# A change to a kernel

A Trainium2 kernel in raw Bass. Each change is traced through the code before it is run; then its result is given, and at the end why.

## The inputs

From the reference program:

~~~python
D_MODEL = 1024
BATCH = 1
SEQ = 1024
DEPTH = 1
DEC_BATCH = 8
DEC_SEQ = 8
PAST_LEN = 1024
PAGE_SIZE = 128
N_META = 16
HEAD_DIM = 64
N_HEADS_A = 8
N_HEADS_B = 8
N_IDX_HEADS = 8
IDX_DIM = 64
TOP_K_MAX = 256
Q_BLOCK = 128
ROPE_THETA = 10000.0
D_FF = 2816
CONV_W = 3
RMS_EPS = 1e-6
WIDTH_A = N_HEADS_A * HEAD_DIM
WIDTH_B = N_HEADS_B * HEAD_DIM
SPLIT_SIZES = (WIDTH_A, WIDTH_A, WIDTH_A, N_IDX_HEADS * IDX_DIM, IDX_DIM, N_IDX_HEADS,
               WIDTH_B, WIDTH_B, WIDTH_B, D_MODEL, D_MODEL)
IN_WIDTH = sum(SPLIT_SIZES)
kernel_name = 'hybrid_dsa_stickbreaking_convffn_step'
_drawn_inputs = setup_inputs
def setup_inputs(seed: int = 0) -> dict:
    key = jax.random.key(seed)
    ks = jax.random.split(key, 24)
    n_pages = PAST_LEN // PAGE_SIZE
    n_phys = (DEC_BATCH * n_pages * 5) // 4
    nrm = lambda k, shape, scale: jax.random.normal(k, shape, jnp.float32) * scale
    page_table = jax.random.permutation(ks[8], n_phys)[:DEC_BATCH * n_pages]
    page_table = page_table.reshape(DEC_BATCH, n_pages).astype(jnp.int32)
    return {
        'x_prompt': nrm(ks[0], (BATCH, SEQ, D_MODEL), 1.0),
        'x_sample': nrm(ks[1], (DEC_BATCH, DEC_SEQ, D_MODEL), 1.0),
        'cache_k_a': nrm(ks[2], (DEPTH, n_phys, PAGE_SIZE, N_HEADS_A, HEAD_DIM), 1.0),
        'cache_v_a': nrm(ks[3], (DEPTH, n_phys, PAGE_SIZE, N_HEADS_A, HEAD_DIM), 1.0),
        'cache_k_idx': nrm(ks[4], (DEPTH, n_phys, PAGE_SIZE, IDX_DIM), 1.0),
        'cache_k_b': nrm(ks[5], (DEPTH, n_phys, PAGE_SIZE, N_HEADS_B, HEAD_DIM), 1.0),
        'cache_v_b': nrm(ks[6], (DEPTH, n_phys, PAGE_SIZE, N_HEADS_B, HEAD_DIM), 1.0),
        'state_conv': nrm(ks[7], (DEPTH, DEC_BATCH, CONV_W - 1, D_FF), 1.0),
        'page_table': page_table,
        'meta_tokens': nrm(ks[9], (N_META, D_MODEL), 1.0),
        'g_attn': 1.0 + nrm(ks[10], (DEPTH, D_MODEL), 0.02),
        'w_in': nrm(ks[11], (DEPTH, D_MODEL, IN_WIDTH), D_MODEL ** -0.5),
        'w_branch_a': nrm(ks[12], (DEPTH, WIDTH_A, D_MODEL), WIDTH_A ** -0.5),
        'w_branch_b': nrm(ks[13], (DEPTH, WIDTH_B, D_MODEL), WIDTH_B ** -0.5),
        'w_o': nrm(ks[14], (DEPTH, D_MODEL, D_MODEL), D_MODEL ** -0.5),
        'g_ffn': 1.0 + nrm(ks[15], (DEPTH, D_MODEL), 0.02),
        'w_up': nrm(ks[16], (DEPTH, D_MODEL, 2 * D_FF), D_MODEL ** -0.5),
        'conv_w': nrm(ks[17], (DEPTH, CONV_W, D_FF), CONV_W ** -0.5),
        'conv_b': nrm(ks[18], (DEPTH, D_FF), 0.02),
        'w_down': nrm(ks[19], (DEPTH, D_FF, D_MODEL), D_FF ** -0.5),
        'g_final': 1.0 + nrm(ks[20], (D_MODEL,), 0.02),
    }
def setup_inputs(seed=0):
    import zlib
    import numpy as np
    out = dict(_drawn_inputs(seed))
    spreads = {}
    factors = {'g_attn': 2.88, 'g_ffn': 2.851, 'conv_b': 5.402, 'g_final': 2.923}
    for name, (base, spread) in spreads.items():
        noise = np.random.default_rng([zlib.crc32(name.encode()), seed]).standard_normal(out[name].shape)
        drawn = base * np.exp(spread * noise) if base else spread * noise
        out[name] = jnp.asarray(drawn.astype(out[name].dtype))
    for name, factor in factors.items():
        out[name] = (out[name] * factor).astype(out[name].dtype)
    return out
~~~

## The kernel

This version passes the check below. Parts that the changes do not touch are left out, as marked.

~~~python
from contextlib import ExitStack, contextmanager
import numpy as np
import concourse.bass as bass
import concourse.mybir as mybir
F32 = mybir.dt.float32
F32R = mybir.dt.float32r
BF16 = mybir.dt.bfloat16
I32 = mybir.dt.int32
ALU = mybir.AluOpType
ACT = mybir.ActivationFunctionType
AX = mybir.AxisListType
P = 128
D = 1024
KC = D // P
META = 16
SEQ = 1024
NP_ROWS = META + SEQ
NB, NQ = 8, 8
# ... lines 19 to 29 left out
NT = (NP_ROWS + P - 1) // P
ROWS = NT * P
TAIL = NP_ROWS - (NT - 1) * P
S_AT = 64
S_ROW = (NT - 1) * P + S_AT
PACKED = NP_ROWS + NB * NQ
# ... lines 36 to 39 left out
O_KB, O_VB, O_GA, O_GB = O_QB + WB, O_QB + 2 * WB, O_QB + 3 * WB, O_QB + 3 * WB + D
IN_W = O_GB + D
# ... lines 42 to 45 left out
    def __init__(self, sem, n=0):
        self.sem, self.n = sem, n
    def up(self, k=1):
        self.n += k
        return self.n
def tile_rows(t):
    return P if t < NT - 1 else TAIL
def key_width(t):
    return min((t + 1) * P, NP_ROWS)
def packed(tiles):
    at, places = 0, {}
    for t in tiles:
        places[t] = at
        at += key_width(t)
# ... lines 60 to 66 stand in the diff
        return nc.alloc_semaphore(f"{tag}_{name}")
    square = sb("square", [P, D])
    gain = sb("gain", [P, D])
    var = sb("var", [P, NT])
    root = sb("root", [P, NT])
    r0 = sb("r0", [P, NT])
    r1 = sb("r1", [P, NT])
# ... lines 74 to 130 stand in the diff
                dve.wait_ge(newton, n + 2)
                dve.tensor_tensor(r1[:, a:b], r0[:, a:b], r0[:, a:b], ALU.mult).then_inc(newton, 1)
                dve.wait_ge(newton, n + 3)
                dve.scalar_tensor_tensor(root[:, a:b], r1[:, a:b], -0.5, var[:, a:b], ALU.mult,
                                         ALU.mult).then_inc(newton, 1)
                dve.wait_ge(newton, n + 4)
                dve.scalar_tensor_tensor(rstd[:, a:b], root[:, a:b], 1.5, r0[:, a:b], ALU.add,
                                         ALU.mult).then_inc(newton, 1)
                dve.wait_ge(newton, n + 5)
            dve.wait_ge(gain_in, 16)
            for t in range(NT + 1):
                for g, (first, _) in enumerate(GROUPS):
                    if t == first:
                        invert_root(g)
                if t < NT:
                    if t >= 2:
                        dve.wait_ge(turns, t - 1)
                    dve.scalar_tensor_tensor(xn[:, t % 2, :], x_all[:, t, :], rstd[:, t:t + 1], gain[:], ALU.mult,
                                             ALU.mult).then_inc(normed, 1)
                if t >= 1:
# ... lines 151 to 162 stand in the diff
                    pe.wait_ge(lo_out, t - 1)
                for c in range(KC):
                    ins = pe.transpose(turned[t % 2][:, c, :], xn[:, t % 2, c * P:(c + 1) * P],
                                       ident[:])
                ins.then_inc(turns, 1)
INDEX_PAIR = [(O_QI, 320, 320), (O_QI + 320, 264, 256)]
HEAD_PAIRS = [[(O_QA, 512, 512), (O_VA, 512, 0)], [(O_KA, 512, 512), (O_QB, 512, 0)]]
PLAIN0, PLAIN_PAIRS = O_KB, 3
def projections(nc, ctx, tag, w_in, cos, sin, hi, lo, w_raw, raw_in, done, proj, head, plain_pairs, behind, selection, load_ahead, load_between=None):
    def sb(name, shape, dt=F32):
        return ctx.enter_context(nc.sbuf_tensor(f"{tag}_{name}", shape, dt))
    def sem(name):
        return nc.alloc_semaphore(f"{tag}_{name}")
# ... lines 176 to 209 left out
    with nc.Block() as block:
# ... lines 211 to 240 left out
        def _(act):
# ... lines 242 to 248 left out
            def body(k, two, following):
                for s in range(2):
                    width, turned = two[s][1:]
                    for t in range(NT):
                        v = NT * s + t
                        if not turned:
# ... lines 255 to 257 left out
                            act.activation(staged[v % RING][:, 0:width], acc[v % RING][:, 0:width],
                                           ACT.Copy).then_inc(evacuated[v % RING], 1)
# ... lines 260 to 319 left out
        def _(pe):
            def body(k, two, following):
                for s in range(2):
                    width = two[s][1]
                    pe.wait_ge(lo_made, 2 * k + s + 1)
                    for t in range(NT):
                        v = NT * s + t
                        if not (is_first(k) and v < RING):
                            pe.wait_ge(evacuated[v % RING], 3 * k + v // RING)
                        at = slice(t * P, (t + 1) * P)
                        out = acc[v % RING][:, 0:width]
                        for c in range(KC):
                            pe.matmul(out, hi[:, c, at], w_hi[s][:, c, 0:width], start=c == 0, stop=False)
                            pe.matmul(out, hi[:, c, at], w_lo[s][:, c, 0:width], start=False, stop=False)
                            ins = pe.matmul(out, lo[:, c, at], w_hi[s][:, c, 0:width], start=False, stop=c == KC - 1)
                        ins.then_inc(products, 1)
            pairs(pe, body)
class Steps:
    def __init__(self, sem, per, unit=1):
        self.sem, self.per, self.unit = sem, per, unit
# ... lines 340 to 348 left out
    for (steps, _, _), value in zip(waits, values):
# ... lines 350 to 367 left out
        at = (2 * u + s) * PAGES + j
# ... lines 369 to 371 left out
class PromptRows:
    def __init__(self, nc, ctx, proj):
        def sb(name, shape):
            return ctx.enter_context(nc.sbuf_tensor(f"pi_{name}", shape, F32))
        self.tiled = proj.rearrange("(t p) n -> p t n", p=P)
        self.q, self.k, self.w = sb("q_rows", [P, NT, P]), sb("k_rows", [P, NT, 2, HD]), sb("w_in_rows", [P, NT, HEADS])
        self.keys_in, self.weights_in, self.rows_in = (nc.alloc_semaphore(f"pi_{n}")
# ... lines 379 to 384 left out
    def load_queries(self, sp, i):
        sp.dma_start(self.q[:], self.tiled[:, :, bass.ds(O_QI + P * i, P)]).then_inc(self.rows_in, 16)
def sample_index(nc, ctx, proj, loads, rows, sel16, later, ident, scores_out):
    def sb(name, shape, dt=F32):
        return ctx.enter_context(nc.sbuf_tensor(f"si_{name}", shape, dt))
    def sem(name):
        return nc.alloc_semaphore(f"si_{name}")
# ... lines 392 to 401 left out
    turned = [ctx.enter_context(nc.psum_tensor(f"si_turned{i}", [P, 512], F32)) for i in range(3)]
    dots = [ctx.enter_context(nc.psum_tensor(f"si_dots{i}", [P, 512], F32)) for i in range(NC)]
    sums = [ctx.enter_context(nc.psum_tensor(f"si_sums{i}", [2 * NQ, 512], F32)) for i in range(2)]
    rows_in, weights_in, padded, stored = sem("rows_in"), sem("weights_in"), sem("padded"), sem("stored")
    weights_set, turns, turned_out, dotted, relued, summed, sums_out = (
        sem(x) for x in ("weights_set", "turns", "turned_out", "dotted", "relued", "summed", "sums_out"))
# ... lines 408 to 412 left out
    with nc.Block() as block:
        @block.sync
        def _(sp):
            for h in range(HEADS):
                for s in range(2):
                    with nc.allow_non_contiguous_dma(reason="32 numbers"):
                        sp.dma_start(w_rows[s * HQ + h * NQ:s * HQ + (h + 1) * NQ, :],
                                     sample_rows[:, O_WI + h:O_WI + h + 1]
                                     .rearrange("(u s q) a -> s q (u a)", s=2, q=NQ)[s]).then_inc(weights_in, 16)
            rows.load(sp)
            for n in range(6 * PAGES, NB * PAGES):
                loads.load(sp, n)
            sp.wait_ge(padded, NU)
            for u in range(NU):
                sp.wait_ge(sums_out, NC * (u + 1))
                sp.dma_start(scores_out[2 * NQ * u:2 * NQ * (u + 1), :], total[u][:]).then_inc(stored, 16)
            sp.wait_ge(stored, 16 * NU)
        @block.gpsimd
        def _(pool):
            for u in range(NU):
                pool.memset(total[u][:, SK:NP_ROWS], LEAST).then_inc(padded, 1)
        @block.tensor
        def _(pe):
            def turn(u):
# ... lines 437 to 442 left out
                if u == 0:
                    pe.wait_ge(rows_in, ROWS_IN)
                pe.transpose(turned[2][:, 0:NQ], new_keys[:, 2 * u:2 * u + 2, :].rearrange("p s d -> p (s d)"),
                             ident[0:NQ, 0:NQ])
                pe.transpose(turned[2][:, P:P + HQ], q_rows[:, 2 * u:2 * u + 2, :].rearrange("p s d -> p (s d)"),
                             ident[0:HQ, 0:HQ]).then_inc(turns, 1)
# ... lines 449 to 477 left out
        def _(act):
            for h in range(HEADS):
                act.dma_start(q_rows[h * NQ:(h + 1) * NQ, :, :], sample_rows[:, O_QI + h * HD:O_QI + (h + 1) * HD]
                              .rearrange("(s q) d -> q s d", q=NQ)).then_inc(rows_in, 16)
            act.dma_start(new_keys[:], sample_rows[:, O_KI:O_KI + HD]
                          .rearrange("(s q) d -> q s d", q=NQ)).then_inc(rows_in, 16)
            def empty(u):
# ... lines 485 to 490 left out
                act.activation(q_t[u % 2][:], turned[2][:, P:P + HQ], ACT.Copy, scale=HD ** -0.5).then_inc(turned_out, 1)
# ... lines 492 to 506 left out
        def _(dve):
            dve.wait_ge(weights_in, WEIGHTS_IN)
            for u in range(NU):
                ins = dve.tensor_scalar(weigh[u][:], sel16[:], w_rows[:, u:u + 1], HEADS ** -0.5, ALU.mult, ALU.mult)
            ins.then_inc(weights_set, 1)
            for u in range(NU):
                for c, (a, n) in enumerate(CH):
                    v = NC * u + c
                    dve.wait_ge(summed, v + 1)
                    if c < NC - 1:
                        dve.tensor_copy(total[u][:, a:a + n], sums[v % 2][:, 0:n]).then_inc(sums_out, 1)
                    else:
                        dve.tensor_copy(total[u][:, a:PAST], sums[v % 2][:, 0:PAST - a])
                        dve.tensor_tensor(total[u][:, PAST:SK], sums[v % 2][:, PAST - a:n], later[:],
                                          ALU.add).then_inc(sums_out, 1)
FULL_T = 2
INDEX_TILES = list(range(FULL_T, NT))
SCORE_AT, SCORES_W = packed(INDEX_TILES)
def prompt_index(nc, ctx, rows, sample_scores, ident, scores):
    def sb(name, shape, dt=F32):
        return ctx.enter_context(nc.sbuf_tensor(f"pi_{name}", shape, dt))
    def sem(name):
        return nc.alloc_semaphore(f"pi_{name}")
# ... lines 530 to 533 left out
    GROUPS = [(0, 4), (4, 4), (8, 1)]
# ... lines 535 to 539 left out
    turned = [ctx.enter_context(nc.psum_tensor(f"pi_turned{i}", [P, 4, P], F32)) for i in range(2)]
    dots = [ctx.enter_context(nc.psum_tensor(f"pi_dots{i}", [P, 512], F32)) for i in range(RING)]
    keys_in, weights_in, rows_in = rows.keys_in, rows.weights_in, rows.rows_in
# ... lines 543 to 545 left out
    turns = Steps(sem("turns"), len(GROUPS))
    q_out = Steps(sem("q_out"), len(GROUPS))
# ... lines 548 to 550 left out
    with nc.Block() as block:
        @block.sync
        def _(sp):
            for i in range(1, PAIRS):
                sp.wait_ge(turns.sem, turns.at(i, -1))
                rows.load_queries(sp, i)
            sp.wait_ge(zeroed, 1)
            sp.dma_start(scores[S_AT:P, SCORE_AT[NT - 1]:SCORES_W], sample_scores).then_inc(samples_in, 16)
            sp.wait_ge(samples_in, 16)
        @block.gpsimd
        def _(pool):
            pool.memset(scores[:], 0.0).then_inc(zeroed, 1)
            pool.wait_ge(added.sem, added.at(PAIRS - 1, NU - 1))
            for t in INDEX_TILES:
                r = tile_rows(t)
                at = scores[0:r, SCORE_AT[t] + t * P:SCORE_AT[t] + t * P + r]
                ins = pool.affine_select(out=at, in_=at, compare_op=ALU.is_ge, fill=LEAST, base=0,
                                         pattern=[[-1, r]], channel_multiplier=1)
            ins.then_inc(selected, 1)
            pool.wait_ge(selected, 1)
        @block.tensor
        def _(pe):
# ... lines 573 to 580 left out
            pe.wait_ge(keys_out, len(GROUPS))
            with pe.Fori(0, PAIRS) as i:
                pe.wait_ge(rows_in, 16 * i + 16)
                for g, (t0, n) in enumerate(GROUPS):
                    pe.wait_ge(q_out.sem, q_out.at(i, last_user(g, 2, len(GROUPS))))
# ... lines 586 to 596 left out
        def _(act):
            for x in (q_out, relued):
                x.credit(act)
            for g, (t0, n) in enumerate(GROUPS):
                act.wait_ge(keys_turned, g + 1)
                act.activation(k_t[:, t0 * P:(t0 + n) * P], dots[g][:, 0:n * P], ACT.Copy).then_inc(keys_out, 1)
            with act.Fori(0, PAIRS) as i:
                act.wait_ge(dotted.sem, dotted.at(i, -1))
                for g, (t0, n) in enumerate(GROUPS):
                    act.wait_ge(turns.sem, turns.at(i, g))
                    act.activation(q_t[:, t0 * P:(t0 + n) * P], turned[g % 2][:, 0:n, :], ACT.Copy,
                                   scale=HD ** -0.5).then_inc(q_out.sem, 1)
                for c, (u, hh, t, a, n) in enumerate(DOTS):
                    act.wait_ge(dotted.sem, dotted.at(i, c))
                    if a == 0:
                        act.wait_ge(added.sem, added.at(i, last_user(u, NR, NU)))
                    r = tile_rows(t)
                    act.activation(relu[u % NR][0:r, a:a + n], dots[c % RING][0:r, 0:n],
                                   ACT.Relu).then_inc(relued.sem, 1)
        @block.vector
        def _(dve):
            added.credit(dve)
            dve.wait_ge(weights_in, 16)
            dve.tensor_scalar(w_rows[:], w_in_rows[:], HEADS ** -0.5, None, ALU.mult).then_inc(scaled, 1)
            dve.wait_ge(scaled, 1)
            dve.wait_ge(zeroed, 1)
            last = [max(c for c, d in enumerate(DOTS) if d[0] == u) for u in range(NU)]
            with dve.Fori(0, PAIRS) as i:
                for u, (t, hh) in enumerate(UNITS):
                    r, w = tile_rows(t), key_width(t)
                    dve.wait_ge(relued.sem, relued.at(i, last[u]))
                    dve.wait_ge(added.sem, added.at(i, u - 1 if hh else u + 1 - NU))
                    total = scores[0:r, SCORE_AT[t]:SCORE_AT[t] + w]
                    dve.scalar_tensor_tensor(total, relu[u % NR][0:r, 0:w], w_rows[0:r, t, bass.ds(2 * i + hh, 1)],
                                             total, ALU.mult, ALU.add).then_inc(added.sem, 1)
class Bisection:
# ... lines 633 to 636 left out
    def __init__(self, nc, ctx, scores):
        n = len(INDEX_TILES)
        self.flags = ctx.enter_context(nc.sbuf_tensor("bi_flags", [P, SCORES_W], BF16))
        def sb(name, dt=F32):
            return ctx.enter_context(nc.sbuf_tensor(f"bi_{name}", [P, n], dt))
# ... lines 642 to 695 left out
class Selection:
# ... lines 697 to 699 left out
    def __init__(self, nc, ctx, search, spare):
# ... lines 701 to 703 left out
        self.low_half, self.high_half, self.carry = (
            ctx.enter_context(nc.sbuf_tensor(f"tk_{n}", [P, len(INDEX_TILES)], I32))
            for n in ("low_half", "high_half", "carry"))
        self.halves, self.ended, self.causal = (nc.alloc_semaphore(f"tk_{n}") for n in ("halves", "ended", "causal"))
    def place_first(self, nc, ctx):
        self.first = ctx.enter_context(nc.sbuf_tensor("tk_first", [P, FULL_T, FULL_T * P], BF16))
# ... lines 710 to 742 left out
        ins = self.search.count_tile(dve, j, ALU.is_le)
# ... lines 744 to 776 left out
def stick(nc, ctx, proj, ident, q_rows, k_rows, qk_in, selection, sample_mask, load_ahead, out_t):
    def sb(name, shape, dt=F32):
        return ctx.enter_context(nc.sbuf_tensor(f"st_{name}", shape, dt))
    def sem(name):
        return nc.alloc_semaphore(f"st_{name}")
# ... lines 782 to 801 left out
    O_GROUPS = [(0, 4), (4, 8), (8, NT)]
# ... lines 803 to 812 left out
    turned = [ctx.enter_context(nc.psum_tensor(f"st_turned{b}", [P, 4, P], F32)) for b in range(NTB)]
# ... lines 814 to 818 left out
        sem(x) for x in ("made", "taken", "scanned", "weighed", "turns", "turns_out", "used", "o_out"))
# ... lines 820 to 822 left out
    with nc.Block() as block:
# ... lines 824 to 847 left out
        def _(pool):
            pool.memset(forbidden[:], 0.0).then_inc(mask_made, 1)
            pool.wait_ge(mask_made, 1)
            pool.affine_select(out=forbidden[:], in_=forbidden[:], compare_op=ALU.is_gt, fill=NEG, base=0,
                               pattern=[[-1, P]], channel_multiplier=1).then_inc(mask_made, 1)
            pool.tensor_copy(spread_one[:], ident[:]).then_inc(mask_made, 1)
            selection.allow_all(pool)
            for g in range(NG):
                r, w = tile_rows(g % NT), key_width(g % NT)
                for hh in range(2):
                    pool.wait_ge(scanned, 2 * g + hh + 1)
                    x = prob[g % R][hh][0:r, 0:w - 1]
                    pool.tensor_tensor(x, x, rest[g % R][hh][0:r, 1:w], ALU.mult).then_inc(weighed, 1)
        @block.tensor
        def _(pe):
# ... lines 863 to 904 left out
            def use(g):
# ... lines 906 to 911 left out
                first, last = O_GROUPS[group_of[t]]
# ... lines 913 to 980 left out
        def _(dve):
            def evacuate(i, k):
                first, last = O_GROUPS[k]
# ... lines 984 to 1001 left out
def sparse(nc, ctx, proj, ident, q_rows, k_rows, rows_in, selection, out_t, loads):
    def sb(name, shape, dt=F32):
        return ctx.enter_context(nc.sbuf_tensor(f"sp_{name}", shape, dt))
    def sem(name):
        return nc.alloc_semaphore(f"sp_{name}")
# ... lines 1007 to 1022 left out
    turned = [ctx.enter_context(nc.psum_tensor(f"sp_turned{b}", [P, 4, P], F32)) for b in range(NTB)]
# ... lines 1024 to 1042 left out
    with nc.Block() as block:
        @block.sync
        def _(sp):
            stored.credit(sp)
            def load_rows(i):
# ... lines 1048 to 1206 left out
class SampleLoads:
# ... lines 1208 to 1214 left out
    def __init__(self, nc, ctx, proj, caches, pages, sample_mask):
        def sb(name, shape, dt=F32):
            return ctx.enter_context(nc.sbuf_tensor(f"sa_{name}", shape, dt, side="right"))
        def sem(name):
            return nc.alloc_semaphore(f"sa_{name}")
# ... lines 1220 to 1228 left out
        self.numbers_in, self.rows_in, self.masks_in = sem("numbers_in"), sem("rows_in"), sem("masks_in")
# ... lines 1230 to 1233 left out
    def load_rows(self, sp, b):
# ... lines 1235 to 1262 left out
def sample_attn(nc, ctx, loads, own2, spread, mine, strict, forbid, ident, out_ts, next_weights, next_place, next_in):
    def sb(name, shape, dt=F32):
        return ctx.enter_context(nc.sbuf_tensor(f"sa_{name}", shape, dt))
    def sem(name):
        return nc.alloc_semaphore(f"sa_{name}")
# ... lines 1268 to 1272 left out
    rows_in, masks_in, keys_in, values_in = loads.rows_in, loads.masks_in, loads.keys_in, loads.values_in
# ... lines 1274 to 1286 left out
    turned = [ctx.enter_context(nc.psum_tensor(f"sa_turned{k}", [P, 512], F32)) for k in range(2)]
# ... lines 1288 to 1308 left out
    with nc.Block() as block:
# ... lines 1310 to 1338 left out
        def _(pool):
            for s in range(2):
                for b in range(2):
                    pool.memset(q_t[b][s][:], 0.0)
                ins = pool.memset(prob_t[s][:], 0.0)
            ins.then_inc(zeroed, 1)
            pool.wait_ge(rows_in, loads.ROWS_IN)
            for b in range(2):
                for i in range(NB // 2):
                    ins = pool.tensor_tensor(q_wide[b][:, i, :, :], q_rows[b][:, i:i + 1, :].to_broadcast([P, 2, HD]),
                                             own2[:, :, None].to_broadcast([P, 2, HD]), ALU.mult)
                ins.then_inc(widened, 1)
            for u in range(NU):
                b = u % 2
                pool.wait_ge(powered, u + 1)
                if u:
                    pool.wait_ge(new_turned, u)
                pool.tensor_tensor(prob_new[:], prob[b][:, None, PAST:SK].to_broadcast([P, NB, NQ]),
                                   mine[:, u // 2, :, None].to_broadcast([P, NB, NQ]), ALU.mult).then_inc(new_spread, 1)
# ... lines 1358 to 1546 left out
        def _(dve):
# ... lines 1548 to 1582 left out
            def subtract(u):
# ... lines 1584 to 1590 left out
            def keep_own(u):
# ... lines 1592 to 1594 left out
                of = z[u % 2][:, 0, 0:P].rearrange("p (a d) -> p a d", a=2)
# ... lines 1596 to 1630 left out
def merge(nc, ctx, proj, out_ts, w_in, hi, lo, x_all, ident, w_o, w_o_in):
    def sb(name, shape, dt=F32):
        return ctx.enter_context(nc.sbuf_tensor(f"me_{name}", shape, dt))
    def sem(name):
        return nc.alloc_semaphore(f"me_{name}")
# ... lines 1636 to 1640 left out
    turned = ctx.enter_context(nc.psum_tensor("me_turned", [P, KC, P], F32))
# ... lines 1642 to 1646 left out
    turns, hi_out, lo_out = sem("turns"), sem("hi_out"), sem("lo_out")
    def o_raw(t):
        return x_all[:, (t - 1) % NT, :].rearrange("p (a n) -> p a n", a=2 * PAIRS)
    with nc.Block() as block:
# ... lines 1651 to 1678 left out
        def _(pool):
            pool.wait_ge(w_lo_made, NT - 1)
            pool.memset(o_raw(NT - 1)[:, :, TAIL:S_AT], 0.0).then_inc(cleared, 1)
        @block.tensor
        def _(pe):
            def turn(t):
                pe.wait_ge(merged, t + 1)
                if t:
                    pe.wait_ge(lo_out, t)
# ... lines 1688 to 1711 left out
        def _(act):
            def split_o(t):
# ... lines 1714 to 1718 left out
                act.activation(o_hi[t % 2][:], o_raw(t), ACT.Copy).then_inc(o_hi_made, 1)
# ... lines 1720 to 1723 left out
            for c in range(2 * PAIRS):
                act.wait_ge(w_in[c], 16)
                act.activation(w_hi[:, c, :], x_all[:, c, :], ACT.Copy).then_inc(w_hi_made, 1)
# ... lines 1727 to 1729 left out
            for t in range(NT):
# ... lines 1731 to 1733 left out
                act.activation(hi[:, :, t * P:(t + 1) * P], turned[:], ACT.Copy).then_inc(hi_out, 1)
# ... lines 1735 to 1737 left out
        def _(dve):
            def split_o(t):
# ... lines 1740 to 1742 left out
                dve.tensor_tensor(o_lo[t % 2][:], o_raw(t), o_hi[t % 2][:].bitcast(F32),
                                  ALU.subtract).then_inc(o_lo_made, 1)
            split_o(0)
            for c in range(2 * PAIRS):
                dve.wait_ge(w_hi_made, c + 1)
                dve.tensor_tensor(w_lo[:, c, :], x_all[:, c, :], w_hi[:, c, :].bitcast(F32),
                                  ALU.subtract).then_inc(w_lo_made, 1)
            split_o(1)
            for t in range(NT):
# ... lines 1752 to 1761 left out
                dve.wait_ge(hi_out, t + 1)
                at = slice(t * P, (t + 1) * P)
                dve.tensor_tensor(lo[:, :, at], turned[:], hi[:, :, at].bitcast(F32), ALU.subtract).then_inc(lo_out, 1)
def output_norm(nc, ctx, load_rows, w_in, gamma, ident, hi, lo, x_all, load_up):
    def sb(name, shape, dt=F32):
        return ctx.enter_context(nc.sbuf_tensor(f"wo_{name}", shape, dt))
    def sem(name):
        return nc.alloc_semaphore(f"wo_{name}")
    RING, LAG = 3, 2
    w_hi, w_lo = sb("w_hi", [P, KC, D], F32R), sb("w_lo", [P, KC, D], F32R)
    square, gain = sb("square", [P, D]), sb("gain", [P, D])
    xn = [sb(f"xn{b}", [P, D]) for b in range(2)]
    sums, var, root, r0, r1, rstd = (sb(n, [P, NT]) for n in ("sums", "var", "root", "r0", "r1", "rstd"))
    acc = [ctx.enter_context(nc.psum_tensor(f"wo_acc{b}", [P, 2, 512], F32)) for b in range(RING)]
    turned = ctx.enter_context(nc.psum_tensor("wo_turned", [P, KC, P], F32))
    x_in = [sem(f"x_in{t}") for t in range(NT)]
    gain_in = sem("gain_in")
    hi_made, lo_made, products, added, squared = (sem("hi_made"), sem("lo_made"), sem("products"), sem("added"),
                                                  sem("squared"))
    newton, rooted, normed, turns, hi_out, lo_out = (sem("newton"), sem("rooted"), sem("normed"), sem("turns"),
                                                     sem("hi_out"), sem("lo_out"))
    def places(t):
        if t == NT - 1:
            return [(slice(t * P, t * P + TAIL), slice(0, TAIL)), (slice(NP_ROWS, PACKED), slice(S_AT, P))]
        return [(slice(t * P, (t + 1) * P), slice(0, P))]
    with nc.Block() as block:
        @block.sync
        def _(sp):
            sp.dma_start(gain[:], gamma.to_broadcast([P, D])).then_inc(gain_in, 16)
            sp.dma_start(x_all[:, NT - 1, :], load_rows[NT - 1]).then_inc(x_in[NT - 1], 16)
            for t in range(KC):
                sp.wait_ge(lo_made, t + 1)
                sp.dma_start(x_all[:, t, :], load_rows[t]).then_inc(x_in[t], 16)
            load_up(sp, 0)
        @block.scalar
        def _(act):
            def take_hi(t):
# ... lines 1799 to 1801 left out
                ins.then_inc(hi_out, 1)
            for c in range(KC):
                act.wait_ge(w_in[c], 16)
                act.activation(w_hi[:, c, :], x_all[:, c, :], ACT.Copy).then_inc(hi_made, 1)
            for t in range(NT):
                act.wait_ge(added, t + 1)
                if t:
                    act.wait_ge(squared, t)
                act.activation(square[:], x_all[:, t, :], ACT.Square, accum_out=sums[:, t:t + 1]).then_inc(squared, 1)
                act.wait_ge(newton, 5 * t + 1)
                act.activation(root[:, t:t + 1], var[:, t:t + 1], ACT.Sqrt).then_inc(rooted, 1)
# ... lines 1813 to 1817 left out
        def _(pe):
            def turn(t):
                pe.wait_ge(normed, t + 1)
                if t:
                    pe.wait_ge(lo_out, t)
# ... lines 1823 to 1844 left out
        def _(dve):
            for c in range(KC):
                dve.wait_ge(hi_made, c + 1)
                dve.tensor_tensor(w_lo[:, c, :], x_all[:, c, :], w_hi[:, c, :].bitcast(F32),
                                  ALU.subtract).then_inc(lo_made, 1)
            def invert_root(t):
                at, n = slice(t, t + 1), 5 * t
                dve.wait_ge(squared, t + 1)
                dve.tensor_scalar(var[:, at], sums[:, at], 1.0 / D, EPS, ALU.mult, ALU.add).then_inc(newton, 1)
                dve.wait_ge(rooted, t + 1)
                dve.reciprocal(r0[:, at], root[:, at]).then_inc(newton, 1)
                dve.wait_ge(newton, n + 2)
                dve.tensor_tensor(r1[:, at], r0[:, at], r0[:, at], ALU.mult).then_inc(newton, 1)
                dve.wait_ge(newton, n + 3)
                dve.scalar_tensor_tensor(root[:, at], r1[:, at], -0.5, var[:, at], ALU.mult, ALU.mult).then_inc(newton, 1)
                dve.wait_ge(newton, n + 4)
                dve.scalar_tensor_tensor(rstd[:, at], root[:, at], 1.5, r0[:, at], ALU.add, ALU.mult).then_inc(newton, 1)
                dve.wait_ge(newton, n + 5)
            def take_lo(t):
                dve.wait_ge(hi_out, t + 1)
                for to, of in places(t):
                    ins = dve.tensor_tensor(lo[:, :, to], turned[:, :, of], hi[:, :, to].bitcast(F32), ALU.subtract)
                ins.then_inc(lo_out, 1)
            dve.wait_ge(gain_in, 16)
# ... lines 1869 to 1882 left out
def ffn(nc, ctx, up_raw, up_in, load_up, w_down, conv_w, conv_b, state, hi, lo, x_all, sums, conv_out):
    def sb(name, shape, dt=F32):
        return ctx.enter_context(nc.sbuf_tensor(f"ff_{name}", shape, dt))
    def sem(name):
        return nc.alloc_semaphore(f"ff_{name}")
# ... lines 1888 to 1913 left out
    squared = sem("squared")
# ... lines 1915 to 1926 left out
    with nc.Block() as block:
        @block.sync
        def _(sp):
            with nc.allow_non_contiguous_dma(reason="the small weights, once"):
                sp.dma_start(w_sb[:], conv_w).then_inc(small_in, 16)
                sp.dma_start(bias_sb[:], conv_b).then_inc(small_in, 16)
                sp.dma_start(state_sb[:], state).then_inc(small_in, 16)
            def load_down(k):
                sp.dma_start(down_raw[:], w_down[bass.ds(k * P, P), :]).then_inc(down_in, 16)
            def body(k, parity, first, last):
                if not last:
                    sp.wait_ge(up_lo_made, k + 1)
                    load_up(sp, k + 1)
                if not first:
                    sp.wait_ge(down_lo_made, k)
                load_down(k)
            steps(sp, body)
            sp.wait_ge(conv_steps, CONV * NF)
            sp.dma_start(conv_out, ends[:]).then_inc(ends_out, 16)
            sp.wait_ge(ends_out, 16)
        @block.gpsimd
        def _(pool):
            pool.memset(a_ext[:, 0:2], 0.0)
            pool.memset(g[:, NP_ROWS:S_ROW], 0.0).then_inc(cleared, 1)
# ... lines 1951 to 1984 left out
        def _(act):
            def split_up(k, parity):
# ... lines 1987 to 1989 left out
                act.activation(up_hi[parity][:], up_raw[:], ACT.Copy).then_inc(up_hi_made, 1)
            def split_down(k):
# ... lines 1992 to 1994 left out
                act.activation(down_hi[:], down_raw[:], ACT.Copy).then_inc(down_hi_made, 1)
            def split_g(k):
# ... lines 1997 to 1999 left out
                act.activation(g_hi[:], g[:], ACT.Copy).then_inc(g_hi_made, 1)
            def body(k, parity, first, last):
                def take(u):
# ... lines 2003 to 2012 left out
                    act.activation(out, up[n][:], ACT.Copy).then_inc(up_out, 1)
# ... lines 2014 to 2029 left out
            for t in range(NT):
                act.wait_ge(down_added.sem, down_added.at(NF - 1, 2 * t + 1))
                if t:
                    act.wait_ge(squared, t)
                act.activation(b_sb[:, 0:D], x_all[:, t, :], ACT.Square, accum_out=sums[:, t:t + 1]).then_inc(squared, 1)
        @block.vector
        def _(dve):
# ... lines 2037 to 2039 left out
            def split_up(k, parity):
                dve.wait_ge(up_hi_made, k + 1)
                dve.tensor_tensor(up_lo[parity][:], up_raw[:], up_hi[parity][:].bitcast(F32),
                                  ALU.subtract).then_inc(up_lo_made, 1)
            def finish(k):
# ... lines 2045 to 2050 left out
                dve.tensor_tensor(g_lo[:], g[:], g_hi[:].bitcast(F32), ALU.subtract).then_inc(g_lo_made, 1)
                dve.wait_ge(down_hi_made, k + 1)
                dve.tensor_tensor(down_lo[:], down_raw[:], down_hi[:].bitcast(F32),
                                  ALU.subtract).then_inc(down_lo_made, 1)
# ... lines 2055 to 2062 left out
            def body(k, parity, first, last):
# ... lines 2064 to 2067 left out
                if not first:
# ... lines 2069 to 2073 left out
                prompt, samples = g[:, 0:NP_ROWS], g[:, S_ROW:ROWS].rearrange("p (s q) -> p s q", q=NQ)
                tap = [w_sb[:, bass.ds(k, 1), j:j + 1].rearrange("p a b -> p (a b)") for j in range(3)]
                bias = bias_sb[:, bass.ds(k, 1)]
                if not first:
                    dve.wait_ge(g_lo_made, k)
                for j in range(3):
                    if j == 0:
                        dve.tensor_scalar(prompt, a_ext[:, 0:NP_ROWS], tap[0], bias, ALU.mult, ALU.add)
                        ins = dve.tensor_scalar(samples, s_ext[:, :, 0:NQ], tap[0], bias, ALU.mult, ALU.add)
                    else:
                        dve.wait_ge(conv_steps, CONV * k + j)
                        dve.scalar_tensor_tensor(prompt, a_ext[:, j:j + NP_ROWS], tap[j], prompt, ALU.mult, ALU.add)
                        ins = dve.scalar_tensor_tensor(samples, s_ext[:, :, j:j + NQ], tap[j], samples,
                                                       ALU.mult, ALU.add)
                    if j == 2:
                        dve.tensor_copy(ends[:, bass.ds(k, 1), 0:2].rearrange("p a b -> p (a b)"),
                                        a_ext[:, NP_ROWS:NP_ROWS + 2])
# ... lines 2091 to 2093 left out
                if not first:
# ... lines 2095 to 2099 left out
def norm_out(nc, ctx, x_all, sums, gain, y):
    def sb(name, shape, dt=F32):
        return ctx.enter_context(nc.sbuf_tensor(f"no_{name}", shape, dt))
    def sem(name):
        return nc.alloc_semaphore(f"no_{name}")
    gain_sb = sb("gain_sb", [P, D])
    var, root, r0, r1, rstd = (sb(n, [P, NT]) for n in ("var", "root", "r0", "r1", "rstd"))
    out = [sb(f"out{t}", [P, D]) for t in range(NT)]
    gain_in, newton, rooted, made, stored = (sem("gain_in"), sem("newton"), sem("rooted"), sem("made"),
                                             sem("stored"))
    with nc.Block() as block:
        @block.sync
        def _(sp):
            sp.dma_start(gain_sb[:], gain.to_broadcast([P, D])).then_inc(gain_in, 16)
            for t in range(NT):
                sp.wait_ge(made, t + 1)
                sp.dma_start(y[t], out[t][:]).then_inc(stored, 16)
            sp.wait_ge(stored, 16 * NT)
        @block.scalar
        def _(act):
            act.wait_ge(newton, 1)
            act.activation(root[:], var[:], ACT.Sqrt).then_inc(rooted, 1)
        @block.vector
        def _(dve):
            dve.tensor_scalar(var[:], sums[:], 1.0 / D, EPS, ALU.mult, ALU.add).then_inc(newton, 1)
            dve.wait_ge(rooted, 1)
            dve.reciprocal(r0[:], root[:]).then_inc(newton, 1)
            dve.wait_ge(newton, 2)
            dve.tensor_tensor(r1[:], r0[:], r0[:], ALU.mult).then_inc(newton, 1)
            dve.wait_ge(newton, 3)
            dve.scalar_tensor_tensor(root[:], r1[:], -0.5, var[:], ALU.mult, ALU.mult).then_inc(newton, 1)
            dve.wait_ge(newton, 4)
            dve.scalar_tensor_tensor(rstd[:], root[:], 1.5, r0[:], ALU.add, ALU.mult).then_inc(newton, 1)
            dve.wait_ge(newton, 5)
            dve.wait_ge(gain_in, 16)
            for t in range(NT):
                dve.scalar_tensor_tensor(out[t][:], x_all[:, t, :], rstd[:, t:t + 1], gain_sb[:], ALU.mult,
                                         ALU.mult).then_inc(made, 1)
def program(nc, a, y, proj, conv_out):
    internal = lambda name, shape, dt=F32: nc.dram_tensor(name, shape, dt, kind="Internal").ap()
    sample_scores = internal("sample_scores", [NB * NQ, NP_ROWS])
    sample_mask = internal("sample_mask", [NB * NQ, SK], BF16)
    out_ts = tuple(internal(f"out_t_{b}", [PAIRS, P, ROWS]) for b in "ab")
    constants = ("ident", "sel16", "later", "own2", "spread", "mine", "strict", "forbid")
    with ExitStack() as whole:
# ... lines 2145 to 2156 stand in the diff
        scores = score_scope.enter_context(nc.sbuf_tensor("scores", [P, SCORES_W], F32, side="right"))
        w_raw = score_scope.enter_context(nc.sbuf_tensor("w_raw", [P, KC, 512], F32, side="right"))
        search = Bisection(nc, mask_scope, scores)
        behind_weights = w_raw[:].rearrange("p c n -> p (c n)")
        stick_rows = [behind_weights[:, ROWS * k:ROWS * (k + 1)].rearrange("p (t n) -> p t n", t=NT) for k in range(2)]
        selection = Selection(nc, mask_scope, search, behind_weights[:, 2 * ROWS:])
        stick_in, sparse_in = nc.alloc_semaphore("stick_in"), nc.alloc_semaphore("sparse_in")
        tiled = proj.rearrange("(t p) n -> p t n", p=P)
        def load_stick(sp):
            sp.dma_start(stick_rows[0], tiled[:, :, O_QB:O_QB + P]).then_inc(stick_in, 16)
            sp.dma_start(stick_rows[1], tiled[:, :, O_KB:O_KB + P]).then_inc(stick_in, 16)
        with nc.cleanup_on_exit():
            with ExitStack() as scope:
                hi, lo = split_rows(scope, "h")
                raw_in = nc.alloc_semaphore("raw_in")
                with ExitStack() as key_scope:
                    index_loads = IndexLoads(nc, key_scope, a["pages"], a["cache_k_idx"])
                    def load_first_block(engine):
                        col, width, _ = INDEX_PAIR[0]
                        engine.dma_start(w_raw[:, :, 0:width], a["w_in"].rearrange("(c p) n -> p c n", p=P)
                                         [:, :, col:col + width]).then_inc(raw_in, 16)
                        index_loads.load_numbers(engine)
                        for n in range(2 * PAGES):
                            index_loads.load(engine, n)
                    def load_pages(engine, v):
                        for n in range(2 * PAGES + 2 * v, min(2 * PAGES + 2 * v + 2, 6 * PAGES)):
# ... lines 2183 to 2190 stand in the diff
                    prompt_rows = PromptRows(nc, key_scope, proj)
                    with ExitStack() as ctx:
                        sample_index(nc, ctx, proj, index_loads, prompt_rows, c["sel16"], c["later"], c["ident"],
                                     sample_scores)
                    with ExitStack() as ctx:
                        prompt_index(nc, ctx, prompt_rows, sample_scores, c["ident"], scores)
                with ExitStack() as ctx:
                    search.semaphores(nc)
                    projections(nc, ctx, "pr", a["w_in"], a["cos"], a["sin"], hi, lo, w_raw, raw_in, 2, proj,
                                HEAD_PAIRS, PLAIN_PAIRS, None, selection, load_stick)
        sparse_rows = [mask_scope.enter_context(nc.sbuf_tensor(f"sp_{n}_rows", [P, NT, P], F32)) for n in "qk"]
# ... lines 2202 to 2205 left out
        with score_scope, ExitStack() as ctx:
            stick(nc, ctx, proj, c["ident"], *stick_rows, stick_in, selection, sample_mask, load_sparse, out_ts[1])
        caches = (a["cache_k_a"], a["cache_v_a"]), (a["cache_k_b"], a["cache_v_b"])
        loads = SampleLoads(nc, load_scope, proj, caches, a["pages"], sample_mask)
        with mask_scope, ExitStack() as ctx:
            sparse(nc, ctx, proj, c["ident"], *sparse_rows, sparse_in, selection, out_ts[0], loads)
        with nc.cleanup_on_exit():
            with ExitStack() as scope:
                x_all = scope.enter_context(nc.sbuf_tensor("x_all", [P, NT, D], F32))
                w_in = [nc.alloc_semaphore(f"branch_w_in{k}") for k in range(2 * PAIRS)]
                w_o_in = [nc.alloc_semaphore(f"w_o_in{k}") for k in range(KC)]
                with load_scope, ExitStack() as ctx:
                    sample_attn(nc, ctx, loads, c["own2"], c["spread"], c["mine"], c["strict"], c["forbid"], c["ident"],
                                out_ts, (a["w_branch_a"], a["w_branch_b"]), x_all, w_in)
                with ExitStack() as wide:
                    hi, lo = split_rows(wide, "m")
                    with ExitStack() as ctx:
                        merge(nc, ctx, proj, out_ts, w_in, hi, lo, x_all, c["ident"], a["w_o"], w_o_in)
# ... lines 2224 to 2230 left out
                    with ExitStack() as ctx:
                        output_norm(nc, ctx, a["x"], w_o_in, a["g_ffn"], c["ident"], hi, lo, x_all, load_up)
                    with ExitStack() as ctx:
                        ffn(nc, ctx, up_raw, up_in, load_up, a["w_down"], a["conv_w"], a["conv_b"], a["state"], hi, lo, x_all,
                            sums, conv_out)
                with ExitStack() as ctx:
                    norm_out(nc, ctx, x_all, sums, a["g_final"], y)
def rotary_tables():
    inv = (10000.0 ** (-np.arange(HD // 2) * 2.0 / HD)).astype(np.float32)
    place = np.zeros(ROWS, np.float32)
    place[:NP_ROWS] = np.arange(NP_ROWS)
# ... lines 2242 to 2247 left out
def kernel(**inputs):
# ... lines 2249 to 2251 left out
    rows = np.concatenate([v["meta_tokens"], v["x_prompt"][0], np.zeros((S_ROW - NP_ROWS, D), np.float32),
                           v["x_sample"].reshape(NB * NQ, D)])
# ... lines 2254 to 2256 left out
    before = np.arange(NQ)[None] < query[:, None]
# ... lines 2258 to 2263 left out
    arrays = {
        "x": rows.reshape(NT, P, D), "w_in": v["w_in"][0], "cos": cos, "sin": sin,
        "ident": np.eye(P), "sel16": (row // HQ * NQ + query)[:, None] == np.arange(2 * NQ)[None],
# ... lines 2267 to 2300 left out
~~~

## The check

Each version is built for the chip and then run in the instruction-level simulator with its race detector on. The run must end, and the outputs must be finite and agree with the reference within bounds. A version can fail by a data race, a semaphore race, a deadlock, NaN or inf, wrong values, a read of memory that it has not written, or a refusal by the build. The simulator fills memory that was never written with NaN and refuses most reads of bytes that still belong to an earlier tile.

## Change 1, to the kernel above

~~~diff
--- before.py
+++ after.py
@@ -60,7 +60,7 @@
     return places, at
 def chunks(width, size=512):
     return [(a, min(size, width - a)) for a in range(0, width, size)]
-def norm_transpose(nc, ctx, tag, load_rows, x_all, sums, gamma, ident, hi, lo, packed, prefetch=None):
+def norm_transpose(nc, ctx, tag, load_rows, x_all, sums, gamma, ident, hi, lo, load_constants, constants_in, prefetch):
     def sb(name, shape, dt=F32):
         return ctx.enter_context(nc.sbuf_tensor(f"{tag}_{name}", shape, dt))
     def sem(name):
@@ -74,57 +74,52 @@
     rstd = sb("rstd", [P, NT])
     xn = sb("xn", [P, 2, D])
     turned = [ctx.enter_context(nc.psum_tensor(f"{tag}_turned{i}", [P, KC, P], F32)) for i in range(2)]
-    rows_in = [sem(f"rows_in{t}") for t in range(NT)] if load_rows is not None else None
+    rows_in = [sem(f"rows_in{t}") for t in range(NT)]
     gain_in, squared, newton, rooted, normed = (sem("gain_in"), sem("squared"), sem("newton"), sem("rooted"),
                                                 sem("normed"))
     turns, hi_out, lo_out = sem("turns"), sem("hi_out"), sem("lo_out")
-    GROUPS = [(0, 5), (5, NT)] if load_rows is not None else [(0, NT)]
-    def places(t):
-        if packed and t == NT - 1:
-            return [(slice(t * P, t * P + TAIL), slice(0, TAIL)), (slice(NP_ROWS, PACKED), slice(S_AT, P))]
-        return [(slice(t * P, (t + 1) * P), slice(0, P))]
+    GROUPS = [(0, 2), (2, 5), (5, NT)]
+    SQUARED_FIRST = 5
+    LAST_OF = {b - 1: g for g, (a, b) in enumerate(GROUPS)}
     with nc.Block() as block:
         @block.sync
         def _(sp):
-            if load_rows is not None:
-                for t in range(NT):
-                    sp.dma_start(x_all[:, t, :], load_rows[t]).then_inc(rows_in[t], 16)
-                    if t == 3:
-                        sp.dma_start(gain[:], gamma.to_broadcast([P, D])).then_inc(gain_in, 16)
-            if load_rows is None:
-                sp.dma_start(gain[:], gamma.to_broadcast([P, D])).then_inc(gain_in, 16)
-            if prefetch:
-                prefetch(sp)
+            for t in range(NT):
+                sp.dma_start(x_all[:, t, :], load_rows[t]).then_inc(rows_in[t], 16)
+                if t == 1:
+                    sp.dma_start(gain[:], gamma.to_broadcast([P, D])).then_inc(gain_in, 16)
+                    load_constants(sp)
+            prefetch(sp)
+            sp.wait_ge(*constants_in)
         @block.scalar
         def _(act):
-            def take_root(g):
-                a, b = GROUPS[g]
-                act.wait_ge(newton, 5 * g + 1)
-                act.activation(root[:, a:b], var[:, a:b], ACT.Sqrt).then_inc(rooted, 1)
-            for t in range(NT if load_rows is not None else 0):
+            def square_rows(t):
                 act.wait_ge(rows_in[t], 16)
                 if t:
                     act.wait_ge(squared, t)
                 act.activation(square[:], x_all[:, t, :], ACT.Square,
                                accum_out=sums[:, t:t + 1]).then_inc(squared, 1)
+            def take_root(g):
+                a, b = GROUPS[g]
+                act.wait_ge(newton, 5 * g + 1)
+                act.activation(root[:, a:b], var[:, a:b], ACT.Sqrt).then_inc(rooted, 1)
+            for t in range(SQUARED_FIRST):
+                square_rows(t)
                 if t + 1 == GROUPS[0][1]:
                     take_root(0)
-            if load_rows is None:
-                take_root(0)
             for t in range(NT):
-                if t + 1 == GROUPS[0][1] and len(GROUPS) > 1:
-                    take_root(1)
+                if t + SQUARED_FIRST - 1 in LAST_OF:
+                    take_root(LAST_OF[t + SQUARED_FIRST - 1])
                 act.wait_ge(turns, t + 1)
-                for to, of in places(t):
-                    ins = act.activation(hi[:, :, to], turned[t % 2][:, :, of], ACT.Copy)
-                ins.then_inc(hi_out, 1)
+                act.activation(hi[:, :, t * P:(t + 1) * P], turned[t % 2][:], ACT.Copy).then_inc(hi_out, 1)
+                if t + SQUARED_FIRST < NT:
+                    square_rows(t + SQUARED_FIRST)
         @block.vector
         def _(dve):
             def invert_root(g):
                 a, b = GROUPS[g]
                 n = 5 * g
-                if load_rows is not None:
-                    dve.wait_ge(squared, b)
+                dve.wait_ge(squared, b)
                 dve.tensor_scalar(var[:, a:b], sums[:, a:b], 1.0 / D, EPS, ALU.mult, ALU.add).then_inc(newton, 1)
                 dve.wait_ge(rooted, g + 1)
                 dve.reciprocal(r0[:, a:b], root[:, a:b]).then_inc(newton, 1)
@@ -151,12 +146,12 @@
                     u = t - 1
                     dve.wait_ge(turns, u + 1)
                     dve.wait_ge(hi_out, u + 1)
-                    for to, of in places(u):
-                        ins = dve.tensor_tensor(lo[:, :, to], turned[u % 2][:, :, of], hi[:, :, to].bitcast(F32),
-                                                ALU.subtract)
-                    ins.then_inc(lo_out, 1)
+                    at = slice(u * P, (u + 1) * P)
+                    dve.tensor_tensor(lo[:, :, at], turned[u % 2][:], hi[:, :, at].bitcast(F32),
+                                      ALU.subtract).then_inc(lo_out, 1)
         @block.tensor
         def _(pe):
+            pe.wait_ge(*constants_in)
             for t in range(NT):
                 pe.wait_ge(normed, t + 1)
                 if t >= 2:
@@ -2145,12 +2140,9 @@
         c = {n: whole.enter_context(nc.sbuf_tensor(f"c_{n}", list(a[n].shape), F32)) for n in constants}
         sums = whole.enter_context(nc.sbuf_tensor("sums", [P, NT], F32))
         constants_in = whole.enter_context(nc.semaphore("constants_in"))
-        with nc.Block() as block:
-            @block.sync
-            def _(sp):
-                for n in constants:
-                    sp.dma_start(c[n][:], a[n]).then_inc(constants_in, 16)
-                sp.wait_ge(constants_in, 16 * len(constants))
+        def load_constants(sp):
+            for n in constants:
+                sp.dma_start(c[n][:], a[n]).then_inc(constants_in, 16)
         def split_rows(ctx, name):
             return tuple(ctx.enter_context(nc.sbuf_tensor(f"{name}_{k}", [P, KC, ROWS], F32R)) for k in ("hi", "lo"))
         load_scope, mask_scope, score_scope = ExitStack(), ExitStack(), ExitStack()
@@ -2183,8 +2175,7 @@
                             index_loads.load(engine, n)
                     with ExitStack() as ctx:
                         x_all = ctx.enter_context(nc.sbuf_tensor("x_in", [P, NT, D], F32))
-                        norm_transpose(nc, ctx, "ni", a["x"], x_all, sums, a["g_attn"], c["ident"], hi, lo, False,
-                                       load_first_block)
+                        norm_transpose(nc, ctx, "ni", a["x"], x_all, sums, a["g_attn"], c["ident"], hi, lo, load_constants, (constants_in, 16 * len(constants)), load_first_block)
                     with ExitStack() as ctx:
                         projections(nc, ctx, "pa", a["w_in"], a["cos"], a["sin"], hi, lo, w_raw, raw_in, 0, proj,
                                     [INDEX_PAIR], 0, HEAD_PAIRS[0][0], None, None, load_pages)
~~~

### Trace

1. The hunks in order.
- The signature of `norm_transpose` drops `packed` and gains `load_constants, constants_in`, and `prefetch` loses its default `None`.
- `rows_in` becomes unconditional, `GROUPS` becomes `[(0, 2), (2, 5), (5, NT)]`, and `SQUARED_FIRST = 5` and `LAST_OF` are new.
- The sync stream sends x tiles 0 and 1, the gain, the eight constants, x tiles 2 to 8, then `prefetch`, and finally waits on `constants_in`.
- The scalar stream squares five tiles, then mixes squares with the copies out of `turned` (semaphores `squared`, `newton`, `rooted`, `turns`, `hi_out`).
- The vector stream always waits on `squared`, and `lo` is written by one instruction.
- The tensor stream first waits on `constants_in`.
- In `program`, the constants block becomes a function, and the call site passes it.

2. Constants. NT = ceil(1040 / 128) = 9. `constants` holds eight names, so the wait is for 128. All eight DMAs increment `constants_in` by 16, and 128 is reachable only when all eight have landed. Does anything read `ident` before that? The transposes do, and `pe.wait_ge(*constants_in)` stands before the first. The sync stream also holds its own end of the block on 128, so later stages that use `sel16` or `later` come after it. The `c` tensors are allocated in `whole` before the call. Closed.

3. Rows and gain. `x_all[:, t, :]` is written under `rows_in[t]`, and `square_rows(t)` waits `rows_in[t]` at 16. DVE reads tile t only after `squared` has reached b for its group, and that square itself followed the row's arrival. `dve.wait_ge(gain_in, 16)` still covers `gain`. These reads are ordered.

4. Shapes. The old call passed `packed` as False, so `places(t)` returned the single pair `slice(t * P, (t + 1) * P)` and `slice(0, P)`. The new `hi[:, :, t * P:(t + 1) * P]` with `turned[t % 2][:]` covers the same [128, 8, 128]. Operand kinds and memories are unchanged.

5. Square reuse. `square[:]` is rewritten on every trip, and `if t: act.wait_ge(squared, t)` orders each write after the previous one. The DVE work on `sums[:, 0:2]` may overlap the ACT write of `sums[:, 2:3]`, but those are different columns. The same holds for `var` and `root`, whose groups take columns 0:2, 2:5 and 5:9.

6. Group 0 by hand. ACT squares tiles 0 and 1 (`squared` = 2), and since `t + 1 == GROUPS[0][1]` at t = 1 it calls `take_root(0)`, which waits `newton` at 1. DVE at t = 0 runs `invert_root(0)`: `squared` >= 2 is met, and `var` lifts `newton` to 1. ACT takes the root and `rooted` becomes 1. DVE continues with the reciprocal (2), the square (3), `root` (4) and `rstd` (5). `newton` ends at 5. ACT goes on to tiles 2, 3 and 4, and `squared` reaches 5. Nothing stalls here.

7. Group 1: where does ACT ask for its root? `LAST_OF` is {1: 0, 4: 1, 8: 2}. The second ACT loop tests `t + SQUARED_FIRST - 1 in LAST_OF`. At t = 0 this is 4, so ACT calls `take_root(1)` before any copy out of PSUM. That call runs `act.wait_ge(newton, 5 * g + 1)`, a wait for 6. The copy that gives `hi_out` its first increment comes later in program order, after `act.wait_ge(turns, 1)`.

8. Who gives `newton` its sixth increment? Only `invert_root(1)`, whose first instruction writes `var[:, 2:5]`. DVE calls it when `t == first`, which is t = 2. The DVE trips before that are:
- t = 0: `invert_root(0)`, then xn slot 0, and `normed` becomes 1. `t >= 1` is false.
- t = 1: no group starts. xn slot 1 is written and `normed` becomes 2. Then u = 0: `dve.wait_ge(turns, u + 1)` is met once PE transposes tile 0. `dve.wait_ge(hi_out, u + 1)` waits for `hi_out` = 1.
DVE can reach t = 2 only after `hi_out` = 1.

9. Can something else supply either value? `hi_out` is incremented only by the ACT copy in the loop, and `newton` only inside `invert_root`. In the five steps of group 0 `newton` stops at 5, one short of 6. PE waits on `constants_in` and `normed`, and from t = 2 on for a slot to be freed. It transposes tiles 0 and 1 and cannot touch either semaphore. ACT at t = 0 holds `newton` >= 6 with `hi_out` = 0, while DVE at t = 1 holds `hi_out` >= 1 with `newton` = 5. The Trainium skill's page "TensorE: Matmul & The Clock Gate" states that the ACT and DVE queues are strict FIFO, so neither engine can pass its blocked wait. The cycle is closed on every schedule.

10. Does the same arithmetic fit elsewhere? In the version before, groups were (0, 5) and (5, 9). ACT called `take_root(1)` at t = 4 with `hi_out` = 4, and DVE entered `invert_root(1)` at t = 5, having waited only for `hi_out` = 4 at t = 4. That lines up. In the new code group 2 is asked for at t = 4 (4 + 4 = 8), again with `hi_out` = 4, and DVE reaches it at t = 5, so group 2 would pass. `squared` for it must reach 9: before t = 4, ACT has squared tiles 5 to 8 after copies 0 to 3, which gives 9. Only group 1, whose first tile is 2, is asked for one trip too early: DVE needs `hi_out` = 1 and ACT has given 0.

11. Anything met before the stall? Space is unchanged: the same tensors remain, and only an initial block has gone. That block took with it the wait for 128 on `constants_in`; it is replaced by the PE wait and the one at the end of the sync stream. Every DMA before the stall has its own destination, and each wait counts full completions. No race or illegal operand appears in the printed lines.

12. Ranking. The sole fault found is the cycle of steps 7 to 9. It is certain and occurs in the first stage of the kernel: ACT waits for `newton` 6 and DVE waits for `hi_out` 1. The forecast is that the kernel stops with both engines waiting and produces no result to compare.

Verdict before the run: it deadlocks (chance of passing: 2 in 100).

### Result

The version deadlocked.

~~~text
DeadlockException: Deadlock detected!
simulate(): machine quiescent with 13 timeline(s) still parked — deadlock:
  Core 0: DVE waits for ACT, ACT waits for DVE.
  The program has branches, so an instruction said to be still to come may never run.
  Core 0: DVE is stuck at I-368 (TensorTensor, kernel.py:150): ni_hi_out (Sem127) is 0 and must be >= 1. ACT I-319 (Activation, kernel.py:114) would add 1, but comes 1 instruction after I-317, where ACT is stuck; 8 more instructions would add to it.
  Core 0: ACT is stuck at I-317 (Activation, kernel.py:105): ni_newton (Sem123) is 5 and must be >= 6. DVE I-370 (TensorScalarPtr, kernel.py:123) would add 1, but comes 1 instruct
~~~

## Trying a fix

Steps 7 to 9 found it: ACT stuck at `ni_newton` 5 of 6, DVE at `ni_hi_out` 0 of 1; the message is cut after ACT's entry. A repair must put copy 0 before `take_root(1)`; moving the call keeps the groups and early squares.

~~~diff
--- before.py
+++ after.py
@@ -109,8 +109,8 @@
                     take_root(0)
             for t in range(NT):
+                act.wait_ge(turns, t + 1)
+                act.activation(hi[:, :, t * P:(t + 1) * P], turned[t % 2][:], ACT.Copy).then_inc(hi_out, 1)
                 if t + SQUARED_FIRST - 1 in LAST_OF:
                     take_root(LAST_OF[t + SQUARED_FIRST - 1])
-                act.wait_ge(turns, t + 1)
-                act.activation(hi[:, :, t * P:(t + 1) * P], turned[t % 2][:], ACT.Copy).then_inc(hi_out, 1)
                 if t + SQUARED_FIRST < NT:
                     square_rows(t + SQUARED_FIRST)
~~~

Copy 0 needs only `turns` 1, so `hi_out` reaches 1, DVE enters `invert_root(1)` with `squared` at 5, and `newton` reaches 6. Group 2's root now follows copy 4: tile 4 is normalised and transposed before DVE enters that group, with `squared` at 9, so no new cycle appears. No count or space changes. The remaining risk is a later fault in the deferred constants or the prefetch that the stall hid. Chance of passing: 90 in 100.

The patched version passed the check.

The patched version passed: the cycle is gone and no later fault shows in the simulator (not run on a chip). It cures the fault and keeps the groups. It also puts group 2's root behind copy 4, which was not needed. "must put copy 0" is too strong: DVE could start group 1 before its `hi_out` wait. "and transposed before" is unenforced; tile 4's transpose needs only `normed` 5 and `lo_out` 3, both given by then. The message is cut inside ACT's entry, not after it.

## Why change 1 failed

The deciding rule is program order on each engine: a wait may stand only where the matching increment can be reached without any signal that the waiting engine gives only after that wait. It comes from the code. Before the change, `take_root(1)` stood behind four copies, enough for DVE's wait in the trip before `invert_root(1)`. The Trainium skill's page "TensorE: Matmul & The Clock Gate" adds that the ACT and DVE queues are strict FIFO, so a chip would hang too (not run).

The trace in hindsight. The forecast of the trace was right, and steps 7 and 8 decided it. The message names the same two waits. The patched version has the same constants scheme and passed the check, which bears out step 2 in the simulator.

To carry over. When a software-pipelined loop on one engine is regrouped, compute for every group the trip at which each engine asks for it, and check that the other engine can reach the matching increment without any signal that this engine gives only after its wait, be it directly or through a third engine.
